# A change to a kernel

A Trainium2 kernel in raw Bass. Each change is traced through the code before it is run; then its result is given, and at the end why.

## The inputs

From the reference program:

~~~python
D_MODEL = 1024
BATCH = 1
SEQ = 1024
DEPTH = 1
CHUNK = 64
Q_BLOCK = 128
HEAD_DIM = D_MODEL // 16
NEG_INF = -1e30
H_A = 4
H_IDX = 4
D_IDX = HEAD_DIM // 2
TOPK_MAX = 256
H_B = 4
CONV_K = 4
H_C = 4
N_PREV_CHUNKS = 8
MAX_REL_PAST = 128
N_REL = CHUNK + MAX_REL_PAST
H_D = 4
DQ_D = HEAD_DIM // 2
W_A = H_A * HEAD_DIM
W_B = H_B * HEAD_DIM
W_C = H_C * HEAD_DIM
W_D = H_D * 2 * DQ_D
W_BRANCH = W_A
N_BRANCH = 4
COL_SIZES = (W_A, W_A, W_A, H_IDX * D_IDX, D_IDX, H_IDX,
             W_B, W_B, W_B, H_B, H_B, W_B,
             W_C, W_C, W_C,
             W_D, W_D, W_D)
C_IN = sum(COL_SIZES)
N_GROUPS = 4
EXPERTS_PER_GROUP = 8
N_EXPERTS = N_GROUPS * EXPERTS_PER_GROUP
TOP_K_INNER = 2
F_EXPERT = D_MODEL // 2
MOE_BLOCK = 128
kernel_name = 'hybrid_gated_dsa_mlstm_band_diffattn_hmoe'
_drawn_inputs = setup_inputs
def setup_inputs(seed: int = 0) -> dict:
    key = jax.random.key(seed)
    ks = jax.random.split(key, 24)
    f32 = jnp.float32
    nl = DEPTH
    def nrm(k, shape, scale):
        return jax.random.normal(k, shape, f32) * scale
    return {
        'x': nrm(ks[0], (BATCH, SEQ, D_MODEL), 1.0),
        'norm_mix_g': 1.0 + nrm(ks[1], (nl, D_MODEL), 0.01),
        'w_in': nrm(ks[2], (nl, D_MODEL, C_IN), D_MODEL ** -0.5),
        'conv_w': nrm(ks[3], (nl, CONV_K, 2 * W_B), CONV_K ** -0.5),
        'conv_b': nrm(ks[4], (nl, 2 * W_B), 0.01),
        'mlstm_i_bias': nrm(ks[5], (nl, H_B), 0.1),
        'mlstm_f_bias': jnp.linspace(3.0, 6.0, H_B, dtype=f32)[None, :] + nrm(ks[6], (nl, H_B), 0.1),
        'mlstm_norm_g': 1.0 + nrm(ks[7], (nl, W_B), 0.01),
        'relpos_bias': nrm(ks[8], (nl, H_C, N_REL), 0.1),
        'diff_lambda': nrm(ks[9], (nl, 4, DQ_D), 0.1),
        'diff_norm_g': 1.0 + nrm(ks[10], (nl, W_D), 0.01),
        'w_branch': nrm(ks[11], (nl, N_BRANCH, W_BRANCH, D_MODEL), W_BRANCH ** -0.5),
        'w_gate': nrm(ks[12], (nl, D_MODEL, N_BRANCH * D_MODEL), D_MODEL ** -0.5),
        'w_out': nrm(ks[13], (nl, D_MODEL, D_MODEL), (N_BRANCH * D_MODEL) ** -0.5),
        'norm_ffn_g': 1.0 + nrm(ks[14], (nl, D_MODEL), 0.01),
        'router_group_w': nrm(ks[15], (nl, D_MODEL, N_GROUPS), D_MODEL ** -0.5),
        'router_group_b': nrm(ks[16], (nl, N_GROUPS), 0.01),
        'router_expert_w': nrm(ks[17], (nl, D_MODEL, N_EXPERTS), D_MODEL ** -0.5),
        'router_expert_b': nrm(ks[18], (nl, N_EXPERTS), 0.01),
        'expert_w1': nrm(ks[19], (nl, N_EXPERTS, D_MODEL, F_EXPERT), D_MODEL ** -0.5),
        'expert_w3': nrm(ks[20], (nl, N_EXPERTS, D_MODEL, F_EXPERT), D_MODEL ** -0.5),
        'expert_w2': nrm(ks[21], (nl, N_EXPERTS, F_EXPERT, D_MODEL), F_EXPERT ** -0.5),
        'final_norm_g': 1.0 + nrm(ks[22], (D_MODEL,), 0.01),
    }
def setup_inputs(seed=0):
    import zlib
    import numpy as np
    out = dict(_drawn_inputs(seed))
    spreads = {}
    factors = {'norm_mix_g': 2.824,
     'conv_b': 27.349,
     'mlstm_i_bias': 64.0,
     'mlstm_norm_g': 45.869,
     'relpos_bias': 8.0,
     'diff_lambda': 4.0,
     'diff_norm_g': 27.688,
     'router_group_b': 31.801,
     'router_expert_b': 11.526,
     'final_norm_g': 31.862,
     'norm_ffn_g': 5.579}
    for name, (base, spread) in spreads.items():
        noise = np.random.default_rng([zlib.crc32(name.encode()), seed]).standard_normal(out[name].shape)
        drawn = base * np.exp(spread * noise) if base else spread * noise
        out[name] = jnp.asarray(drawn.astype(out[name].dtype))
    for name, factor in factors.items():
        out[name] = (out[name] * factor).astype(out[name].dtype)
    return out
~~~

## The kernel

This version passes the check below. Parts that the changes do not touch are left out, as marked.

~~~python
from contextlib import ExitStack
import concourse.bass as bass
from concourse import mybir
F32 = mybir.dt.float32
F32R = mybir.dt.float32r
I32 = mybir.dt.int32
U32 = mybir.dt.uint32
ALU = mybir.AluOpType
ACT = mybir.ActivationFunctionType
AX = mybir.AxisListType
P = 128
SEQ = 1024
DM = 1024
NT = SEQ // P
KC = DM // P
CH = 64
HD = 64
NH = 4
W = NH * HD
# ... lines 20 to 31 left out
N_OV = (2 * SEQ - NE) // CAP
# ... lines 33 to 52 left out
    def link(ins):
        count[0] += 1
        ins.then_inc(sem, 1)
        eng.wait_ge(sem, count[0])
    return link
def build(nc, a):
    ctx = ExitStack()
    with ctx:
# ... lines 61 to 75 left out
        s.psum = ctx.enter_context(nc.psum_tensor("psum", [P, 8, 512], F32))
        s.ident = sb("ident", [P, P], 204)
        s.h_hi, s.h_lo = sb("h_hi", [P, KC, SEQ], 0, F32R), sb("h_lo", [P, KC, SEQ], 32, F32R)
        s.q1, s.k1, s.v1 = sb("q1", [P, 2, SEQ], 64), sb("k1", [P, 2, SEQ], 72), sb("v1", [P, NT, W], 80)
# ... lines 80 to 155 left out
        s.late = {n: sb("late_" + n, shape, at) for n, shape, at in (
# ... lines 157 to 209 left out
def project(nc, a, s):
    sb, sem, psum = s.sb, s.sem, s.psum
# ... lines 212 to 232 left out
    wts = [sb(f"wts{i}", [P, NH, P], 147.25 + 2 * i) for i in range(2)]
    o_sum = sb("o_sum", [P, NH, HD + 1], 151.25)
    vw = sb("vw", [P, NT - 1, NH, HD + 1], 155.25)
    state = sb("state", [P, NT - 1, NH, HD + 1], 163.25)
    ex = [sb(f"ex{i}", [P, NH, P], 187.25 + 2 * i) for i in range(2)]
    ends = sb("ends", [P, 2, NT, NH], 201.25)
    decay = sb("decay", [P, 3, NT, NH], 201.5)
# ... lines 240 to 270 left out
    step_ready, state_ready, b_arg = sem("step_ready"), sem("state_ready"), sem("b_arg")
    b_scores, b_exp, b_masked = sem("b_scores"), sem("b_exp"), sem("b_masked")
    b_weights, b_pv, b_normed = sem("b_weights"), sem("b_pv"), sem("b_normed")
    idx_blocks = list(range(2, NT))
    SPILLED = range(T_QC, T_QD)
    kept = {T_QB: s.q1, T_KB: s.k1, T_QD: s.q2, T_KD: s.k2}
    B_AT = T_QC + 2
    def heads_of(x):
        return x.rearrange("p (h d) -> p h d", d=HD + 1)
# ... lines 280 to 285 left out
    with nc.Block() as block:
        @block.sync
        def _(sp):
# ... lines 289 to 317 left out
            for t in range(NT):
                sp.wait_ge(tok_taken, 2 * NT + t + 1)
                for kind in range(2):
                    at = 4 * SEQ + t * W
                    sp.dma_start(s.spill[1 - kind, :, at:at + W], v_buf[t % 2][:, kind * W:(kind + 1) * W]
# ... lines 323 to 337 left out
        def _(pool):
# ... lines 339 to 349 left out
            pool.tensor_copy(far[:, :, 0:511], rel[:, :, 0:1].to_broadcast([P, NH, 511]))
            pool.tensor_copy(far[:, :, 511:511 + N_REL], rel[:, :, :])
            pool.tensor_copy(far[:, :, 511 + N_REL:768],
                             rel[:, :, N_REL - 1:N_REL].to_broadcast([P, NH, 768 - 511 - N_REL])).then_inc(far_ready, 1)
# ... lines 354 to 361 left out
            for b in range(NT):
                pool.wait_ge(b_exp, b + 1)
                e = ex[b % 2][:, :, :]
# ... lines 365 to 367 left out
        def _(act):
# ... lines 369 to 487 left out
            nc.scalar.activation(decay[:, :, :, :], decay[:, :, :, :], ACT.Exp).then_inc(prep_taken, 1)
            for i in range(T_QC, NTT):
                b = i - B_AT
                if 0 <= b < NT:
                    act.wait_ge(b_arg, b + 2)
                    nc.scalar.activation(ex[b % 2][:, :, :], ex[b % 2][:, :, :], ACT.Exp).then_inc(b_exp, 1)
# ... lines 494 to 501 left out
        def _(dve):
# ... lines 503 to 543 left out
            dve.wait_ge(small_in, 32)
            s.split_low(dve, 0)
            s.split_low(dve, 1)
            def v_low(c):
                for q in range(4):
                    dve.wait_ge(wv_high, 4 * c + q + 1)
                    nc.vector.tensor_tensor(wv_lo[:, 2 * q:2 * q + 2, :], wv[:, 2 * q:2 * q + 2, :],
                                            wv_hi[:, 2 * q:2 * q + 2, :].bitcast(F32), ALU.subtract).then_inc(wv_low, 1)
            v_low(0)
            dve.wait_ge(soft_ready, 1)
            link(nc.vector.tensor_scalar(rows[1][:, :], rows[1][:, :], 0.0, None, ALU.min))
            link(nc.vector.tensor_tensor(rows[1][:, :], rows[1][:, :], rows[2][:, :], ALU.subtract))
            link(nc.vector.memset(rows[3][:, :], 1.0))
            link(nc.vector.tensor_tensor_scan(rows[2][:, :], rows[3][:, :], rows[1][:, :], 0.0,
                                              ALU.mult, ALU.add))
            link(nc.vector.tensor_tensor(rows[0][:, :], rows[0][:, :], rows[2][:, :], ALU.subtract))
            link(nc.vector.tensor_tensor_scan(rows[3][:, :], rows[0][:, :], rows[0][:, :], 0.0,
                                              ALU.max, ALU.max))
            link(nc.vector.tensor_scalar(s.negm[:, :], rows[3][:, :], -1.0, None, ALU.mult))
            nc.vector.tensor_tensor(rows[1][:, :], s.negm[:, :], rows[2][:, :],
                                    ALU.subtract).then_inc(rows_done, 1)
            s.split_low(dve, 2)
            dve.wait_ge(far_out, 16)
            n = 0
            for b in idx_blocks:
                wd = width(b)
                sc = s.sel[:, SEL_AT[b]:SEL_AT[b] + wd]
                for h in range(NH):
                    dve.wait_ge(idx_taken, n + 1)
                    wi = s.g12[:, b, h:h + 1]
                    if h == 0:
                        ins = nc.vector.tensor_scalar(sc, relu[n % 2][:, 0:wd], wi, None, ALU.mult)
                    else:
                        ins = nc.vector.scalar_tensor_tensor(out=sc, in0=relu[n % 2][:, 0:wd], scalar=wi, in1=sc,
                                                             op0=ALU.mult, op1=ALU.add)
                    ins.then_inc(relu_used, 1)
                    n += 1
                    dve.wait_ge(relu_used, n)
                    if n == 4:
                        s.split_low(dve, 3)
                    if h < NH - 1 and b > idx_blocks[0]:
                        s.select(link, 3)
                link(nc.vector.memset(s.sel[0:CH, SEL_AT[b] + wd - CH:SEL_AT[b] + wd], NEG))
            v_low(1)
            s.select(link, 5)
            for n in range(4):
                if n:
                    silu(n - 1)
                s.split_low(dve, T_QB + n + 2)
                convolve(n)
                s.select(link, 4)
            silu(3)
            dve.wait_ge(loads_in, 48)
            for k in range(2):
                ins = nc.vector.tensor_tensor_reduce(out=s.lam_in[:, 2 * k, :], in0=s.lam_in[:, 2 * k, :],
                                                     in1=s.lam_in[:, 2 * k + 1, :], scale=1.0, scalar=0.0,
                                                     op0=ALU.mult, op1=ALU.add, accum_out=s.lam[:, k:k + 1])
            ins.then_inc(lam_ready, 1)
            s.select(link, 34)
            dve.wait_ge(prep_ready, 1)
            link(nc.vector.tensor_copy(ends[:, :, :, :].rearrange("p k t h -> p (k t h)"),
                                       psum[:, 3, 0:2 * NT * NH]))
            link(nc.vector.memset(decay[:, 1:3, 0, :], 0.0))
            nc.vector.tensor_tensor(decay[:, 0, :, :], s.a_tok[:, :, :], ends[:, 0, :, :], ALU.add)
            nc.vector.tensor_tensor(decay[:, 1, 1:NT, :], ends[:, 1, 1:NT, :], ends[:, 0, 0:NT - 1, :],
                                    ALU.subtract)
            nc.vector.tensor_tensor(decay[:, 2, 1:NT, :], ends[:, 0, 1:NT, :], ends[:, 0, 0:NT - 1, :],
                                    ALU.subtract).then_inc(b_arg, 1)
            s.select(link, 8)
            def b_exponent(b):
                if b == 0:
                    dve.wait_ge(neg_in, 16)
                if b >= 2:
                    dve.wait_ge(b_weights, b - 1)
                link(nc.vector.tensor_tensor(ex[b % 2][:, :, :], negb[:, b, :, :],
                                             s.a_tok[:, b, :].unsqueeze(2).to_broadcast([P, NH, P]), ALU.add))
                nc.vector.tensor_scalar(ex[b % 2][:, :, :], ex[b % 2][:, :, :], 0.0, None,
                                        ALU.min).then_inc(b_arg, 1)
            def b_norm(b):
                dve.wait_ge(b_pv, b + 1)
# ... lines 624 to 633 stand in the diff
                link(nc.vector.tensor_tensor(inv[:, :], o[:, :, HD], s.enm[:, b, :], ALU.max))
                link(nc.vector.scalar_tensor_tensor(out=inv[:, :], in0=o[:, :, HD], scalar=-1.0,
                                                    in1=inv[:, :], op0=ALU.mult, op1=ALU.max))
                link(nc.vector.reciprocal(inv[:, :], inv[:, :]))
                nc.vector.tensor_tensor(
                    s.q1[:, :, b * P:(b + 1) * P].rearrange("p c (h d) -> p c h d", d=HD),
                    o[:, :, 0:HD].rearrange("p (c h) d -> p c h d", c=2),
                    inv[:, :].rearrange("p (c h) -> p c h", c=2).unsqueeze(3).to_broadcast([P, 2, 2, HD]),
                    ALU.mult).then_inc(b_normed, 1)
                dve.wait_ge(b_normed, b + 1)
            dve.wait_ge(prep_taken, NT // 2 + 1)
            nc.vector.tensor_tensor(vw[:, :, :, :], s.vB[:, 0:NT - 1, :, :],
                                    decay[:, 0, 0:NT - 1, :].unsqueeze(3).to_broadcast([P, NT - 1, NH, HD + 1]),
                                    ALU.mult).then_inc(state_ready, 1)
            s.split_low(dve, T_QC + 2)
            for b in range(NT - 1):
                dve.wait_ge(step_ready, b + 1)
                step = heads_of(psum[:, b % 4, 0:NH * (HD + 1)])
                if b:
                    link(nc.vector.tensor_tensor(state[:, b, :, :], state[:, b - 1, :, :],
                                                 decay[:, 2, b, :].unsqueeze(2).to_broadcast([P, NH, HD + 1]),
                                                 ALU.mult))
                    ins = nc.vector.tensor_tensor(state[:, b, :, :], state[:, b, :, :], step, ALU.add)
                else:
                    ins = nc.vector.tensor_copy(state[:, b, :, :], step)
                ins.then_inc(state_ready, 1)
                dve.wait_ge(state_ready, b + 2)
            for k in range(2):
                dve.wait_ge(v_stored[k], 32 * NT // 2)
            for i in range(B_AT, NTT):
                b = i - B_AT
                if 0 < b <= NT:
                    b_norm(b - 1)
                if b < NT:
                    b_exponent(b)
                heads = s.q1[:, :, :].rearrange("p c (n d) -> p (c n) d", d=HD)
                if b == NT:
                    link(nc.vector.tensor_tensor(sq[:, :, :], heads, heads, ALU.mult))
                    nc.vector.tensor_reduce(out=ms[:, :], in_=sq[:, :, :], axis=AX.X, op=ALU.add
                                            ).then_inc(squares_summed, 1)
                s.split_low(dve, i + 1)
                if b < NT:
                    s.select(link, 5)
                elif b == NT:
                    dve.wait_ge(roots, 1)
                    link(nc.vector.reciprocal(ms[:, :], ms[:, :]))
                    link(nc.vector.tensor_tensor(heads, heads, ms[:, :].unsqueeze(2).to_broadcast([P, NT * NH, HD]),
                                                 ALU.mult))
                else:
                    dve.wait_ge(gain_ready, 1)
                    yy = s.q1[:, :, :].rearrange("p c (t n) -> p c t n", n=P)
                    nc.vector.tensor_tensor(yy, yy, s.oB[:, :, :].rearrange("p t (c n) -> p c t n", c=2),
                                            ALU.mult).then_inc(s.y_ready, 1)
                    dve.wait_ge(lam_ready, 2)
                    link(nc.vector.tensor_tensor(s.lam[:, 4:5], s.lam[:, 3:4], s.lam[:, 2:3], ALU.subtract))
                    link(nc.vector.tensor_scalar(s.lam[:, 4:5], s.lam[:, 4:5], -0.2, None, ALU.add))
                if b < NT:
                    dve.wait_ge(b_scores, 2 * b + 2)
# ... lines 692 to 701 stand in the diff
            pe.wait_ge(ident_ready, 2)
            def tok_part(n, bank, cols, w_hi, w_lo, first, count):
                t = n % NT
                for i in range(first, first + count):
                    k, r = i // 3, i % 3
                    x, w = ((s.h_hi, w_hi), (s.h_hi, w_lo), (s.h_lo, w_hi))[r]
                    ins = nc.tensor.matmul(psum[:, bank, 0:cols], x[:, k, t * P:(t + 1) * P], w[:, k, 0:cols],
                                           start=(i == 0), stop=(i == 3 * KC - 1))
                if first + count == 3 * KC:
                    ins.then_inc(tok_ready, 1)
            def turn(t):
                pe.wait_ge(normed, t + 1)
                for q in range(2):
                    n = 2 * t + q
                    if n >= 4:
                        pe.wait_ge(h_low, n - 3)
                    for c in range(4):
                        ins = nc.tensor.transpose(psum[:, n % 4, c * P:(c + 1) * P],
                                                  xs[:, t, (4 * q + c) * P:(4 * q + c + 1) * P], s.ident[:, :])
                    ins.then_inc(xT_ready, 1)
            turn(0)
            for t in range(NT):
                if t + 1 < NT:
                    turn(t + 1)
                if t == 0:
                    pe.wait_ge(w12_low, 2)
                pe.wait_ge(h_low, 2 * t + 2)
                if t >= 4:
                    pe.wait_ge(tok_taken, t - 3)
                tok_part(t, 4 + t % 4, GW, w12_hi, w12_lo, 0, 3 * KC)
            pe.wait_ge(tok_taken, NT)
            for g in range(2):
                for t in range(NT):
                    ins = nc.tensor.transpose(psum[0:NH, 4 + 2 * g + t // 4, (t % 4) * P:(t % 4 + 1) * P],
                                              s.g12[:, t, NH * (g + 1):NH * (g + 2)], s.ident[:, :])
                ins.then_inc(gate_rows, 1)
            def head(x, h, b):
                r = HD * (h % 2)
                return x[r:r + HD, h // 2, b * P:(b + 1) * P]
            def b_ends():
                pe.wait_ge(tok_taken, 3 * NT)
                for g in range(NH):
                    nc.tensor.matmul(psum[:, 3, g:NT * NH:NH], s.sel4[:, g, :], s.negm[:, P - 1:SEQ:P],
                                     start=True, stop=True)
                for t in range(NT):
                    ins = nc.tensor.transpose(psum[:, 3, (NT + t) * NH:(NT + t + 1) * NH],
                                              s.negm[:, t * P:(t + 1) * P], s.ident[0:NH, 0:NH])
                ins.then_inc(prep_ready, 1)
            def b_keys(n):
                if n == 0:
                    pe.wait_ge(conv_done, 4)
                if n >= 2:
                    pe.wait_ge(prep_taken, n - 1)
                for q in range(4):
                    b, c = 2 * n + q // 2, q % 2
                    ins = nc.tensor.transpose(psum[:, n % 2, q * P:(q + 1) * P],
                                              s.k1[:, c, b * P:(b + 1) * P], s.ident[:, :])
                ins.then_inc(prep_ready, 1)
            def b_step(b):
                pe.wait_ge(state_ready, max(1, b - 2))
                for c in range(2):
                    ins = nc.tensor.matmul(psum[:, b % 4, 2 * c * (HD + 1):2 * (c + 1) * (HD + 1)],
                                           kt[:, b, c * P:(c + 1) * P],
# ... lines 765 to 791 stand in the diff
                    pe.wait_ge(b_normed, b)
                for h in range(NH):
                    ins = nc.tensor.matmul(psum[:, 3, h * (HD + 1):(h + 1) * (HD + 1)],
                                           wts[b % 2][:, h, :], s.vB[:, b, h, :], start=True, stop=True)
                ins.then_inc(b_pv, 1)
            def b_part(i, p):
                b = i - B_AT
                if i == T_QC:
                    if p == 0:
                        b_ends()
                    elif p <= NT // 2:
                        b_keys(p - 1)
                elif i == T_QC + 1:
                    if 2 <= p < 5:
                        b_step(2 * p - 4)
                        b_step(2 * p - 3)
# ... lines 808 to 819 stand in the diff
                pe.wait_ge(s.w_low_done, i + 1)
                for h in range(2):
                    for k in range(KC):
                        at = h * KC + k - 1
                        if i >= T_QC and at >= 0 and at % 3 == 0 and at <= 12:
                            b_part(i, at // 3)
                        if i == T_QC + 1 and at == 14:
                            b_part(i, 5)
                        for r, (w, x) in enumerate(((s.w_hi[i % 2], s.h_hi), (s.w_hi[i % 2], s.h_lo),
                                                    (s.w_lo[i % 2], s.h_hi))):
                            ins = nc.tensor.matmul(psum[:, bank + h, :], w[:, k, :], x[:, k, h * 512:(h + 1) * 512],
                                                   start=(k == 0 and r == 0), stop=(k == KC - 1 and r == 2))
                ins.then_inc(s.w_used, 1)
            for i in range(2):
                tile(i, 2 * i)
            pe.wait_ge(idx_proj_taken, 4)
            pe.wait_ge(soft_ready, 1)
            n = 0
            for b in idx_blocks:
                wd = width(b)
                for h in range(0, NH, 2):
                    if n >= 2:
                        pe.wait_ge(idx_taken, n)
                    for c0 in range(0, wd, 512):
                        c1 = min(wd, c0 + 512)
                        for g in range(2):
                            row = DI * (h + g)
                            ins = nc.tensor.matmul(psum[:, 4 + 2 * g + c0 // 512, 0:c1 - c0],
                                                   idx_qk[row:row + DI, 0, b * P:(b + 1) * P],
                                                   idx_qk[row:row + DI, 1, c0:c1], start=True, stop=True)
                            if c1 == wd:
                                ins.then_inc(idx_ready, 1)
                    if n == 0:
                        pe.wait_ge(wv_low, 4)
                    for part in range(n, n + 2):
                        t = part // 3
                        if part % 3 == 0 and t >= 4:
                            pe.wait_ge(tok_taken, NT + t - 3)
                        tok_part(NT + t, t % 4, 512, wv_hi, wv_lo, 8 * (part % 3), 8)
                    n += 2
            pe.wait_ge(rows_done, 1)
            pe.wait_ge(idx_taken, 23)
            for g in range(2):
                for t in range(NT):
                    at = (g * NT + t) * NH
                    ins = nc.tensor.transpose(psum[:, 4, at:at + NH], rows[g][:, t * P:(t + 1) * P],
                                              s.ident[0:NH, 0:NH])
            ins.then_inc(gate_cols, 1)
            def proj(i):
                if i == T_QB:
                    pe.wait_ge(idx_taken, 24)
                elif i == T_QB + 1:
                    pe.wait_ge(gate_cols_taken, 2)
                else:
                    pe.wait_ge(proj_taken, i - 3)
                tile(i, 4 + 2 * ((i + 1) % 2))
            for i in range(T_QB, T_QC):
                proj(i)
            pe.wait_ge(wv_low, 8)
            for t in range(NT):
                pe.wait_ge(tok_taken, 2 * NT + t - 3)
                tok_part(2 * NT + t, t % 4, 512, wv_hi, wv_lo, 0, 3 * KC)
            for i in range(T_QC, NTT):
                proj(i)
def attend(nc, a, s):
    sb, sem, psum = s.sb, s.sem, s.psum
    pbuf = [sb(f"pbuf{i}", [P, SEQ], 139.25 + 4 * i) for i in range(4)]
    pt = [sb(f"pt{i}", [P, 512], 155.25 + 2 * i) for i in range(4)]
    sq = sb("sq", [P, NT * NH, HD], 163.25)
    bias = sb("bias", [P, NH, BAND], 112.25)
    mask01 = sb("mask01", [P, 3 * P], 202)
    zeros = sb("zeros", [CAP, DM], 191.25)
    gate_out = [sb(f"gate_out{i}", [P, 512], 187.25 + 2 * i) for i in range(2)]
    s.yT_again = yT_again = [sb("yT_again0", [P, 2, SEQ], 80), sb("yT_again1", [P, 2, SEQ], 72)]
    s.yA = sb("yA", [P, 2, SEQ], 112.25)
    out_of = {"C": s.q1, "A": s.yA}
    q_of = {"B": s.q1, "D": s.q2, "C": s.q1, "A": s.q2}
    k_of = {"B": s.k1, "D": s.k2, "C": s.k1, "A": s.k2}
    gainD, lam = s.gainD, s.lam
    stat = sb("stat", [P, 4, 8], 205.125)
# ... lines 900 to 967 left out
    def by_head(x):
        return x.rearrange("p (c h) -> p c h", c=2).unsqueeze(3).to_broadcast([P, 2, 2, HD])
    with nc.Block() as block:
        @block.sync
        def _(sp):
            def bring(kind, done):
                n = "CA".index(kind)
                for dst, at in ((q_of[kind], 0), (k_of[kind], 2)):
                    sp.dma_start(dst[:, :, :].rearrange("p c n -> p (c n)"), s.spill[n, :, at * SEQ:(at + 2) * SEQ]
# ... lines 977 to 984 left out
            for k in range(2 * NGT):
# ... lines 986 to 991 left out
                if k in range(16, 30, 2):
                    at = NE + (k - 16) // 2 * N_OV // 7
                    sp.wait_ge(zeros_ready, 1)
                    sp.dma_start(s.ys[at * CAP:(at + N_OV // 7) * CAP, :].rearrange("(b p) n -> p b n", p=CAP),
                                 zeros[:, :].unsqueeze(1).to_broadcast([CAP, N_OV // 7, DM])).then_inc(zeros_stored, 16)
# ... lines 997 to 999 left out
                for n, at in ((0, 12), (1, 41)):
                    if k == at:
                        sp.wait_ge(pt_copied, copied_by["BD"[n]])
                        sp.dma_start(s.yT_back[n], k_of["BD"[n]][:, :, :]).then_inc(yT_stored, 16)
                    if k == at + 1:
# ... lines 1005 to 1031 left out
        def _(act):
# ... lines 1033 to 1038 left out
            at, m = [0], [0]
            def copy_group():
                what, g0, ng, last = groups[at[0]]
                act.wait_ge(pt_ready, at[0] + 1)
                src = psum[:, 4 + at[0] % 2, 0:ng * P]
# ... lines 1044 to 1052 left out
                at[0] += 1
            def copy_strings():
                while at[0] < len(groups) and isinstance(groups[at[0]][0], str):
# ... lines 1056 to 1068 left out
            for u in range(NB + 1):
# ... lines 1070 to 1084 left out
                while u and (isinstance(groups[at[0]][0], str) or groups[at[0]][0] < u):
# ... lines 1086 to 1123 left out
        def _(dve):
# ... lines 1125 to 1159 left out
            def masked(u):
# ... lines 1161 to 1167 left out
                elif b < 2:
# ... lines 1169 to 1181 left out
            def more(u):
# ... lines 1183 to 1186 left out
                elif u == NB + 3:
                    nc.vector.tensor_reduce(out=ms[:, :], in_=sq[:, :, :], axis=AX.X, op=ALU.add
                                            ).then_inc(squares_summed, 1)
                elif u == NB + 8:
                    dve.wait_ge(roots, 1)
                    link(nc.vector.reciprocal(ms[:, :], ms[:, :]))
                    link(nc.vector.tensor_tensor(heads, heads, ms[:, :].unsqueeze(2).to_broadcast([P, NT * NH, HD]),
                                                 ALU.mult))
                elif u == NB + 9:
                    yy = q_of["D"][:, :, :].rearrange("p c (t n) -> p c t n", n=P)
                    nc.vector.tensor_tensor(yy, yy, gainD[:, :].rearrange("p (c n) -> p c n", c=2).unsqueeze(2)
                                            .to_broadcast([P, 2, NT, P]), ALU.mult).then_inc(y_ready, 1)
# ... lines 1199 to 1227 left out
        def _(pe):
            def head(x, h, t0, n):
                r = HD * (h % 2)
                return x[r:r + HD, h // 2, t0 * P:(t0 + n) * P]
# ... lines 1232 to 1375 left out
def mix(nc, a, s):
    sb, sem, psum = s.sb, s.sem, s.psum
    order = "BDCA"
    raw = {"A": s.yA, "B": s.yT_again[0], "C": s.q1, "D": s.yT_again[1]}
# ... lines 1380 to 1545 left out
def route(nc, a, s):
    sb, sem, psum = s.sb, s.sem, s.psum
# ... lines 1548 to 1569 left out
    both, cum = sb("r_both", [P, NT, NE], 180), sb("r_cum", [P, NT, NE], 181)
# ... lines 1571 to 1609 left out
        link = chained(pool, s.pool_chain)
# ... lines 1611 to 1664 left out
    def vector(dve):
        link = chained(dve, s.dve_chain)
# ... lines 1667 to 1693 left out
        def choose(t):
# ... lines 1695 to 1707 left out
            link(nc.vector.tensor_tensor(e1[:, :].rearrange("p (g e) -> p g e", g=NG),
                                         lge.rearrange("p (g e) -> p g e", g=NG),
                                         og[:, :].unsqueeze(2).to_broadcast([P, NG, EG]), ALU.add))
# ... lines 1711 to 1719 left out
            elif t == NT - 1:
# ... lines 1721 to 1727 left out
            ins = nc.vector.tensor_tensor(g_d[:, t, :], lgg, col(0).to_broadcast([P, NG]), ALU.subtract)
# ... lines 1729 to 1733 left out
        def place(n, t0, t1):
# ... lines 1735 to 1741 left out
            for k in range(2):
                ins = nc.vector.tensor_tensor(hot_c[:, k, t0:t1, :],
                                              iota_c[:, :].unsqueeze(1).to_broadcast([P, t1 - t0, CAP]),
                                              asg[:, 0, k, t0:t1].unsqueeze(2).to_broadcast([P, t1 - t0, CAP]),
                                              ALU.is_equal)
            ins.then_inc(hot_ready, 1)
        def numbers(t0, t1):
            for k in range(2):
                ins = nc.vector.tensor_tensor(picked[:, k, t0:t1, :], hot[:, k, t0:t1, :],
                                              iota_e[:, :].unsqueeze(1).to_broadcast([P, t1 - t0, NE]), ALU.mult)
# ... lines 1752 to 1755 left out
        nc.vector.tensor_tensor(rw[:, :, :], rw[:, :, :],
                                gain_col[:, :].unsqueeze(2).to_broadcast([P, KC, NG + NE]), ALU.mult
# ... lines 1758 to 1786 left out
        link(nc.vector.tensor_reduce(out=v[:, 2, :], in_=g_e[:, :, :], axis=AX.X, op=ALU.add))
# ... lines 1788 to 1799 left out
    def tensor(pe):
        def positions(t0, t1):
            at = psum[:, 7, t0 * NE:t1 * NE]
            nc.tensor.matmul(at, triu[:, :], both[:, t0:t1, :].rearrange("p t e -> p (t e)"), start=True, stop=False)
            nc.tensor.matmul(at, ones[:, :], cum[:, t0:t1, :].rearrange("p t e -> p (t e)"), start=False,
# ... lines 1805 to 1878 left out
def experts(nc, a, s):
    sb, sem, psum = s.sb, s.sem, s.psum
# ... lines 1881 to 1910 left out
    UP, Y = 4, 6
    Y_END = 0
# ... lines 1913 to 1937 left out
    def y_banks(end=False):
        at = Y_END if end else Y
        return psum[0:CAP, at:at + 2, :]
# ... lines 1941 to 1948 left out
    def overflow(eng, body, before=None):
# ... lines 1950 to 2014 left out
    def tensor(pe):
# ... lines 2016 to 2025 left out
        def down(i, j, first, halves=range(2), end=False):
            t_hi, t_lo = hT_of[end]
            at = Y_END if end else Y
            for q in halves:
# ... lines 2030 to 2035 left out
                for c in range(2):
                    f = 2 * q + c
                    for r, (x, w) in enumerate(((t_hi, w_h), (t_hi, wb_lo[j][q]), (t_lo, w_h))):
                        for h in range(2):
                            ins = nc.tensor.matmul(psum[0:CAP, at + h, :], x[:, f, :],
# ... lines 2041 to 2174 left out
    def vector(dve):
# ... lines 2176 to 2196 left out
        link = chained(dve, s.dve_chain)
        def line(r):
            return asg[:, r, :, :].rearrange("p k t -> p (k t)")
        def blocks_of_experts():
            dve.wait_ge(s.late_ready, 1)
            link(nc.vector.tensor_tensor(many[:, :, :], s.totals[:, :].unsqueeze(2).to_broadcast([P, NE, MORE]),
                                         late["steps"][:, :].unsqueeze(1).to_broadcast([P, NE, MORE]), ALU.is_gt))
# ... lines 2204 to 2206 left out
            nc.vector.tensor_copy(s.ov_i[:, 1, :], cnt[0:1, 2, NE - 1:NE].to_broadcast([1, N_OV])
# ... lines 2208 to 2210 left out
            link(nc.vector.tensor_tensor(some, line(0).unsqueeze(2).to_broadcast([P, 2 * NT, MORE]),
                                         late["steps"][:, :].unsqueeze(1).to_broadcast([P, 2 * NT, MORE]),
# ... lines 2213 to 2218 left out
            link(nc.vector.tensor_tensor(hot2[:, :, :], late["e"][:, :].unsqueeze(1).to_broadcast(every),
                                         line(1).unsqueeze(2).to_broadcast(every), ALU.is_equal))
# ... lines 2221 to 2256 left out
        link(nc.vector.tensor_tensor(picked2[:, :, :], hot2[:, :, :],
                                     cnt[:, 0, :].unsqueeze(1).to_broadcast(every), ALU.mult))
        link(nc.vector.tensor_reduce(out=line(2), in_=picked2[:, :, :], axis=AX.X, op=ALU.add))
        link(nc.vector.scalar_tensor_tensor(out=line(5), in0=line(3), scalar=float(NE - 1), in1=line(2),
                                            op0=ALU.add, op1=ALU.add))
# ... lines 2262 to 2264 left out
        link(nc.vector.scalar_tensor_tensor(out=line(7), in0=line(5), scalar=float(CAP), in1=line(4),
                                            op0=ALU.mult, op1=ALU.add))
        nc.vector.tensor_copy(s.row_of[:, :], line(7)).then_inc(s.rows_set, 1)
        some = [1, N_OV, NE]
        link(nc.vector.tensor_tensor(cmpj[:, :, :], late["b"][0:1, 0:N_OV].unsqueeze(2).to_broadcast(some),
                                     cnt[0:1, 2, :].unsqueeze(1).to_broadcast(some), ALU.is_ge))
        link(nc.vector.tensor_reduce(out=s.ov_f[:, 0, :], in_=cmpj[:, :, :], axis=AX.X, op=ALU.add))
        link(nc.vector.tensor_scalar(s.ov_f[:, 0, :], s.ov_f[:, 0, :], float(NE - 1), None, ALU.min))
        nc.vector.tensor_copy(s.ov_i[:, 0, :], s.ov_f[:, 0, :]).then_inc(ov_table, 1)
        def before():
            dve.wait_ge(a_used, 4 * NE)
            nc.vector.tensor_tensor(over_c[:, :, :], late["c"][:, :].unsqueeze(1).to_broadcast([P, 2 * NT, CAP]),
                                    line(4).unsqueeze(2).to_broadcast([P, 2 * NT, CAP]), ALU.is_equal)
            wide = [P, 2 * NT, N_OV + 1]
            nc.vector.tensor_tensor(over_b[:, :, :],
                                    late["b"][:, NE:NE + N_OV + 1].unsqueeze(1).to_broadcast(wide),
                                    line(5).unsqueeze(2).to_broadcast(wide), ALU.is_equal).then_inc(over_hot, 1)
            dve.wait_ge(over_hot, 1)
            for k in range(2):
                mine = slice(k * NT, (k + 1) * NT)
                ins = nc.vector.tensor_tensor(over_b[:, mine, :], over_b[:, mine, :].bitcast(F32),
                                              late["tok"][:, :].unsqueeze(2).to_broadcast([P, NT, N_OV + 1]),
# ... lines 2287 to 2336 left out
        link = chained(dve, s.dve_chain)
# ... lines 2338 to 2355 left out
def laid_out(i):
# ... lines 2357 to 2360 left out
    col, at = {}, 0
    for n, z in sizes.items():
        col[n] = w[:, :, at:at + z]
        at += z
# ... lines 2365 to 2406 left out
~~~

## The check

Each version is built for the chip and then run in the instruction-level simulator with its race detector on. The run must end, and the outputs must be finite and agree with the reference within bounds. A version can fail by a data race, a semaphore race, a deadlock, NaN or inf, wrong values, a read of memory that it has not written, or a refusal by the build. The simulator fills memory that was never written with NaN and refuses most reads of bytes that still belong to an earlier tile.

## Change 1, to the kernel above

~~~diff
--- before.py
+++ after.py
@@ -624,10 +624,12 @@
                 o = o_sum[:, :, :]
                 own = heads_of(psum[:, 3, 0:NH * (HD + 1)])
                 if b:
-                    link(nc.vector.scalar_tensor_tensor(
-                        out=o, in0=heads_of(psum[:, 2, 0:NH * (HD + 1)]), scalar=HD ** -0.5,
-                        in1=decay[:, 1, b, :].unsqueeze(2).to_broadcast([P, NH, HD + 1]),
-                        op0=ALU.mult, op1=ALU.mult))
+                    for r in range(2):
+                        ins = nc.vector.scalar_tensor_tensor(
+                            out=o_sum[:, r:NH:2, :], in0=heads_of(psum[:, r, 2 * P:2 * P + 2 * (HD + 1)]),
+                            scalar=HD ** -0.5, in1=decay[:, 1, b, r:NH:2].unsqueeze(2).to_broadcast([P, 2, HD + 1]),
+                            op0=ALU.mult, op1=ALU.mult)
+                    link(ins)
                     link(nc.vector.tensor_tensor(o, o, own, ALU.add))
                 else:
                     o = own
@@ -692,10 +694,12 @@
                     dve.wait_ge(b_masked, b + 1)
                     if b >= 2:
                         dve.wait_ge(b_pv, b - 1)
-                    nc.vector.scalar_tensor_tensor(out=wts[b % 2][:, :, :].rearrange("p h n -> p (h n)"),
-                                                   in0=psum[:, 1, :], scalar=HD ** -0.5,
-                                                   in1=ex[b % 2][:, :, :].rearrange("p h n -> p (h n)"),
-                                                   op0=ALU.mult, op1=ALU.mult).then_inc(b_weights, 1)
+                    for r in range(2):
+                        ins = nc.vector.scalar_tensor_tensor(
+                            out=wts[b % 2][:, r:NH:2, :],
+                            in0=psum[:, r, 0:2 * P].rearrange("p (j n) -> p j n", n=P), scalar=HD ** -0.5,
+                            in1=ex[b % 2][:, r:NH:2, :], op0=ALU.mult, op1=ALU.mult)
+                    ins.then_inc(b_weights, 1)
                 s.select(link, 6 if b < NT else 2)
         @block.tensor
         def _(pe):
@@ -765,27 +769,22 @@
                                            vw[:, b, 2 * c:2 * c + 2, :].rearrange("p h d -> p (h d)"),
                                            start=True, stop=True)
                 ins.then_inc(step_ready, 1)
-            def b_score(b, odd):
-                if odd:
-                    pe.wait_ge(b_scores, 2 * b + 1)
-                elif b:
+            def b_score(b):
+                if b:
                     pe.wait_ge(b_weights, b)
                 else:
                     pe.wait_ge(state_ready, NT)
-                for h in (odd, odd + 2):
-                    ins = nc.tensor.matmul(psum[:, 1, h * P:(h + 1) * P], head(s.k1, h, b), head(s.q1, h, b),
-                                           start=True, stop=True)
-                ins.then_inc(b_scores, 1)
-            def b_off(b, odd):
-                if odd:
-                    pe.wait_ge(step_ready, NT - 1 + b)
-                else:
-                    pe.wait_ge(b_normed, b)
-                for h in (odd, odd + 2):
-                    ins = nc.tensor.matmul(psum[:, 2, h * (HD + 1):(h + 1) * (HD + 1)], head(s.q1, h, b),
-                                           state[HD * odd:HD * odd + HD, b - 1, h, :], start=True, stop=True)
-                if not odd:
-                    ins.then_inc(step_ready, 1)
+                for h in range(NH):
+                    ins = nc.tensor.matmul(psum[:, h % 2, h // 2 * P:(h // 2 + 1) * P], head(s.k1, h, b),
+                                           head(s.q1, h, b), start=True, stop=True)
+                    if h >= 2:
+                        ins.then_inc(b_scores, 1)
+            def b_off(b):
+                pe.wait_ge(b_normed, b)
+                for h in range(NH):
+                    odd, at = h % 2, 2 * P + h // 2 * (HD + 1)
+                    nc.tensor.matmul(psum[:, odd, at:at + HD + 1], head(s.q1, h, b),
+                                     state[HD * odd:HD * odd + HD, b - 1, h, :], start=True, stop=True)
             def b_own(b):
                 pe.wait_ge(b_weights, b + 1)
                 if b:
@@ -808,12 +807,10 @@
                     elif p == 5:
                         b_step(6)
                 elif 0 <= b < NT:
-                    if p == 0:
-                        b_score(b, 0)
-                    elif p == 1:
-                        b_score(b, 1)
-                    elif p < 4 and b:
-                        b_off(b, p - 2)
+                    if p == 1:
+                        if b:
+                            b_off(b)
+                        b_score(b)
                     elif p == 4:
                         b_own(b)
             def tile(i, bank):
~~~

### Trace

1. The hunks, in order.
- H1, `b_norm` (VectorE): one read of bank 2 becomes two reads, bank r columns 256:386, into `o_sum[:, r:NH:2, :]`; one `link`.
- H2, weights (VectorE): one read of bank 1 becomes two reads, bank r columns 0:256, into `wts[b % 2][:, r:NH:2, :]`; one increment of `b_weights`.
- H3, `b_score` and `b_off` (TensorE): head h goes to bank h % 2. Removed: the waits on `b_scores` 2b+1 and on `step_ready` NT-1+b, and the increment of `step_ready` in `b_off`. `b_scores` rises on h = 2 and 3.
- H4, `b_part`: at p == 1, `b_off(b)` then `b_score(b)`; p == 0, 2, 3 are now empty; `b_own` stays at p == 4.

2. Layout. Scores: h0 bank 0 columns 0:128, h1 bank 1 0:128, h2 bank 0 128:256, h3 bank 1 128:256. The read `psum[:, r, 0:2 * P]` as (j n) gives head r + 2j, which matches `r:NH:2`. Off terms: `at` is 256 for h = 0, 1 and 321 for h = 2, 3, width 65, ending at 386, below 512. The read 256:386 splits into two heads of 65, matching `o_sum[:, r:NH:2, :]` and `decay[:, 1, b, r:NH:2]`. The `state` slice is the old one. Heads land where they are read.

3. Operands. Each new `scalar_tensor_tensor` has one PSUM input, one SBUF input, an immediate scalar and an fp32 SBUF output. Every operand has a partition dim plus two free dims: `wts` steps 256 and 1, `o_sum` steps 130 and 1, `decay` steps 2 and 0. None steps past the tensor's row. Each matmul output lies inside one bank. No operand breaks a rule.

4. Row tiles. `head` starts at partition `HD * (h % 2)`, so even heads use rows 0:64 and odd heads rows 64:128. The Trainium skill, "PSUM — Partial Sum Buffer", states that different row tiles may not write one bank at the same time; the removed waits separated the two tiles in a shared bank. Now bank 0 takes only even heads and bank 1 only odd heads, in both functions. Those two waits have nothing left to guard.

5. Written-bits. `b_score(b)` with `start=True` follows `b_off(b)` in the same bank. It clears bits, not data, and every matmul here is a single `start=True, stop=True` group. The off values at 256:386 stay readable.

6. Semaphore counts. `b_scores` rises twice per block, reaching 2b+2 after h = 3: 2 at b = 0, 8 at b = 3, 16 at b = 7. `dve.wait_ge(b_scores, 2 * b + 2)` needs both increments, and block b+1 cannot increment before `pe.wait_ge(b_weights, b + 1)`. The value 2b+2 therefore has one meaning. `step_ready` now ends at 7; the printed waiter, `dve.wait_ge(step_ready, b + 1)`, asks for 1 to 7.

7. Weights read against TensorE writes, same block. The read of banks 0 and 1 waits for 2b+2. The Trainium skill, "TensorE: Matmul & The Clock Gate", states that matmuls start and end in program order. The increment on h = 3 is the last write to either bank in this block, since H4 puts `b_off` before `b_score`. During the read TensorE runs `tile` matmuls, which `proj` sends to `4 + 2 * ((i + 1) % 2)`, banks 4 to 7; `b_own` waits on `b_weights` b+1 and writes bank 3.

8. Does `b_off(b)` write banks 0 and 1 while weights(b-1) or `b_norm(b-1)` read them? It waits `b_normed` b. For b = 1: `b_own(0)` waits `b_weights` 1, sits earlier in the TensorE stream, and raises `b_pv` to 1; `b_norm(0)` waits `b_pv` 1 and raises `b_normed` to 1. For b = 4 the values are 4, 4, 4; for b = 7 they are 7. Both readers are finished by `pe.wait_ge(b_normed, b)`. The first of the two weights reads carries no increment; it precedes the incrementing one in the VectorE queue, which the PSUM page calls strict FIFO.

9. `b_score(b)` against `b_norm(b-1)`. For b ≥ 1 the `b_normed` wait in `b_off(b)` comes just before it. For b = 0 there is no earlier norm. `b_norm(b)` reads the off terms after `dve.wait_ge(b_pv, b + 1)`, raised by `b_own(b)`, later than `b_off(b)` and `b_score(b)`. The same wait protects its overwrite of `s.q1` block b, which both functions read.

10. Earlier users of bank 0, new to this phase. `b_step` writes bank b % 4; VectorE reads it and raises `state_ready`: 1 for `vw`, plus 7, total 8 = NT. `b_score(0)` waits `state_ready` NT, so all step reads are done, and `state` is written before `b_off(1)`. `b_keys` writes banks n % 2; its reader raises `prep_taken` in lines left out. VectorE waits `prep_taken` NT // 2 + 1 = 5 before the `vw` increment, so those reads precede `state_ready`. The `tok_part` banks are released by `pe.wait_ge(tok_taken, 3 * NT)` in `b_ends`. Later users of banks 0 and 1 are in the next block, whose lines are left out; the last `b_norm(7)` lies inside this block.

11. VectorE neighbours. In H1 the two writes to `o_sum` are disjoint by head. `link(ins)` waits for the second to complete before `tensor_tensor(o, o, own)` reads both halves, and the first stands ahead of it in the queue. The earlier readers of `o_sum` end at `dve.wait_ge(b_normed, b + 1)`. In H2 the halves of `wts` are disjoint, `dve.wait_ge(b_pv, b - 1)` still frees the slot, `b_masked` covers `ex`, and `b_exponent(b)` waits `b_weights` b-1 before rewriting `ex`.

12. Deadlock? VectorE trip b runs `b_norm(b-1)`, `b_exponent(b)`, `split_low(i + 1)`, then waits on scores. TensorE in tile i waits `w_low_done` i+1, then `b_normed` b at p == 1. `w_low_done` i+1 comes from `split_low(i)`, in the previous trip (`T_QC + 2` before the loop for b = 0). `b_norm(b-1)` needs only `b_own(b-1)` from tile i-1. `split_low` is left out; before the change the odd scores, which VectorE also waited for, stood at p == 1 as well, so VectorE's position relative to tile i is unmoved. The `b_normed` b wait moves from p == 2 to p == 1, ahead of the scores, and its producer precedes the score wait in VectorE order. No cycle forms.

13. Weighing. No fault follows from the printed lines. The riskiest new access is `b_off(b)` and `b_score(b)` writing banks that VectorE reads twice per block; `pe.wait_ge(b_normed, b)` closes the write side and `dve.wait_ge(b_scores, 2 * b + 2)` with `dve.wait_ge(b_pv, b + 1)` the read side. The version is expected to pass.

Verdict before the run: it passes the check (chance of passing: 88 in 100).

### Result

The version passed the check. It also gave the right result on a Trainium2 chip.

## Why change 1 passed

A near version failed with a data race:

~~~text
PsumBankConflict: PSUM bank conflict (core 0): DVE READ(psum) and the earlier PE WRITE(psum) both use PSUM bank 0, partitions 0-31, and nothing orders them: the earlier instruction is PE instruction #1213 and engine DVE is only synchronized with PE instructions through #1210.
Prior Instruction I-2873 :  PE Matmult out=[dt.float32@psum_set+321:[[4096, 128], [1, 65]]] in=[dt.float32@state_113_set+130:[[1820, 64], [1, 65]], dt.float32@q1_52_set+1152:[[2048, 64], [1, 128]]] start_tensor_calc=True stop_tensor_calc=True tile_size=(64, 128) tile_position=(0, 0) 
[cut]
~~~

From that version to this one:

~~~diff
--- before.py
+++ after.py
@@ -809,7 +809,7 @@
                 elif 0 <= b < NT:
                     if p == 1:
-                        b_score(b)
                         if b:
                             b_off(b)
+                        b_score(b)
                     elif p == 4:
                         b_own(b)
~~~

The weak spot is that banks 0 and 1 now hold both the scores (columns 0:256) and the off terms (256:386), while `b_off`'s matmuls raise no semaphore. The rule is from the Trainium skill, "PSUM — Partial Sum Buffer": two engines on one bank × quadrant collide even at different addresses.

The order `b_off(b)`, then `b_score(b)`, at `p == 1` keeps it right. Matmuls end in program order, so the `b_scores` increment on h = 3 follows every write of the block to either bank, and `dve.wait_ge(b_scores, 2 * b + 2)` covers all eight (four at b = 0).

The near version issued `b_score(b)` first. The message's write is `b_off(1)`, h = 2: PSUM offset 321 = 256 + 65, `state` offset 130 = 2 × 65, `q1` offset 1152 = 1024 + 128, tile position (0, 0). VectorE was synchronized only through #1210, likely the last score; #1213 is three later, matching h = 0, 1, 2. The read is not named; it is likely `psum[:, r, 0:2 * P]` with r = 0. Message and skill page agree.

The same order also puts `pe.wait_ge(b_normed, b)` ahead of the score writes, separating them from `b_norm(b - 1)`'s reads; that failure is not run. The passing version was also right on a chip.

The trace in hindsight. Step 7 decided it: the increment on h = 3 is the last write to banks 0 and 1 because `b_off` precedes `b_score`, exactly the order the near version lacked. Step 9 named the second protection that order gives. Steps 6, 10 and 12 rested partly on left-out lines: other waiters on `step_ready`, the reader of `b_keys`, the next block, and `split_low`. Steps 8 and 11 took the FIFO queue as completion order for the first of two VectorE instructions. The pass settles these doubts for the check, and the chip run showed no harm from them.

To carry over. When a change packs two matmul results into one PSUM bank × quadrant, check that each VectorE reader of that bank × quadrant waits, directly or through another engine, for the increment of a matmul or drain (or of a TensorE instruction behind such a drain) at or after the last write there that does not itself wait for that reader, whatever columns it writes. Matmuls into that bank × quadrant that raise no semaphore must be issued before the instruction whose increment the reader waits for, directly or through another engine, unless TensorE first waits for that reader.
